# A change to a kernel

A Trainium2 kernel in raw Bass. Each change is traced through the code before it is run; then its result is given, and at the end why.

## The inputs

From the reference program:

~~~python
D_MODEL = 1024
BATCH = 1
SEQ = 512
DEPTH = 1
N_META = 16
GLA_H = 4
GLA_DK = D_MODEL // 2 // GLA_H
GLA_DV = D_MODEL // GLA_H
GLA_LR = 16
GLA_TAU = 16.0
GLA_CHUNK = 64
DSA_H = 16
DSA_DH = D_MODEL // DSA_H
DSA_Q_LORA = D_MODEL // 4
DSA_KV_LAT = D_MODEL // 8
IDX_H = 8
IDX_D = 64
TOPK_MAX = 256
QBLK = 128
ML_H = 4
ML_DK = D_MODEL // 2 // ML_H
ML_DV = D_MODEL // ML_H
ML_CONV = 4
ML_CHUNK = 64
T5_BUCKETS = 32
T5_MAX_DIST = 128
D_FF = 4 * D_MODEL
EPS = 1e-6
NEG = -1e30
COL_SPLITS = (
    GLA_H * GLA_DK, GLA_H * GLA_DK, GLA_H * GLA_DV, GLA_H * GLA_DV, GLA_LR,
    DSA_Q_LORA, DSA_KV_LAT, IDX_D, IDX_H,
    ML_H * ML_DK, ML_H * ML_DK, ML_H * ML_DV, ML_H * ML_DV, ML_H, ML_H,
    D_MODEL, D_MODEL, D_MODEL,
)
N_COLS = sum(COL_SPLITS)
kernel_name = "hybrid_gla_dsa_mlstm_trunk"
~~~

The reference program's inputs, by name, type and shape:

~~~text
x: float32 [1, 512, 1024]
meta_tokens: float32 [16, 1024]
t5_bias: float32 [32, 16]
g_pre_mix: float32 [1, 1024]
w_in: float32 [1, 1024, 9696]
b_in: float32 [1, 9696]
w_gla_a2: float32 [1, 16, 512]
b_gla_a: float32 [1, 512]
g_gla_head: float32 [1, 256]
w_br_gla: float32 [1, 1024, 1024]
g_dsa_q: float32 [1, 256]
w_dsa_uq: float32 [1, 256, 2048]
w_idx_q: float32 [1, 256, 512]
g_dsa_kv: float32 [1, 128]
w_dsa_uv: float32 [1, 16, 128, 64]
idx_ln_g: float32 [1, 64]
idx_ln_b: float32 [1, 64]
w_br_dsa: float32 [1, 1024, 1024]
ml_conv: float32 [1, 4, 1024]
ml_f_bias: float32 [1, 4]
g_ml_head: float32 [1, 256]
w_br_ml: float32 [1, 1024, 1024]
w_out: float32 [1, 1024, 1024]
g_post_mix: float32 [1, 1024]
g_pre_mlp: float32 [1, 1024]
w_up: float32 [1, 1024, 4096]
w_down: float32 [1, 4096, 1024]
g_post_mlp: float32 [1, 1024]
~~~

## The kernel

This version passes the check below. Parts that the changes do not touch are left out, as marked.

~~~python
import concourse.bass as bass
from concourse import mybir
from contextlib import ExitStack
FP32 = mybir.dt.float32
F32R = mybir.dt.float32r
BF16 = mybir.dt.bfloat16
U32 = mybir.dt.uint32
ACT = mybir.ActivationFunctionType
ALU = mybir.AluOpType
D = 1024
SEQ = 512
META = 16
# ... lines 13 to 15 left out
KT = D // P
QT = SEQ // P
HEADS = 4
DK = D // 2 // HEADS
DV = D // HEADS
DSA_H = 16
IDX_H = 8
TOPK = 128
FF = 4 * D
FT = FF // P
# ... lines 26 to 34 left out
BIAS_AT = [368, 256, 128, 0]
# ... lines 36 to 93 left out
        self.kind, self.m, self.kt, self.both, self.rhs, self.off, self.width = kind, m, kt, both, rhs, off, width
def plan():
    chunks, tiles = [], {}
    state = {"done": 0, "slot": 0, "freed": [0, 0]}
    def tile(name, use, new=0, kind="F", **k):
# ... lines 99 to 133 left out
    for m in range(2):
        feature(f"gb{m}", "w_in", C_GATE + D + m * P)
    c = chunk("w_idx_q", 0, 512, 2)
    for m in range(4):
        tile(f"iq{m}", [c], int(m == 3), kind="F", m=P, kt=2, both=False, rhs="cq", off=m * P, width=512)
# ... lines 139 to 143 left out
    def gate(name):
        m = int(name[2:])
        feature(name, "w_in", (C_MO if name[:2] == "mo" else C_GATE + D) + m * P)
# ... lines 147 to 187 left out
    for h in range(HEADS):
# ... lines 189 to 191 left out
        else:
            gates("tc", C_GATE + 2 * D, 0, 2)
        if h + 1 < HEADS:
            all_values(f"mv{h + 1}", C_MV + (h + 1) * DV)
    gates("tc", C_GATE + 2 * D, 2, 8)
    for m in range(8):
        feature(f"yc{m}", "w_br_ml", m * P, rhs="y")
    for hf in range(2):
# ... lines 200 to 207 left out
    for hf in range(2):
        for n in range(FT // 2):
            c = chunk("w_down", hf * 512, 512, 2, 2 * n)
            tile(f"down{hf}_{n}", [c], 1, kind="O")
            state["slot"] ^= 1
            state["freed"][tiles[f"down{hf}_{n}"].slot] -= 1
# ... lines 214 to 228 left out
def build(nc, a, line, scratch, rows, out):
    chunks, real, tl = plan()
    ctx = ExitStack()
    with ctx:
# ... lines 233 to 266 left out
        (table, L, PT, PTm, kvT, kvn, kvm, keep, low, psm, prec, q4, qlat, S, top8, rl, wi, stage) = region(YO, [
# ... lines 268 to 271 left out
            ("top8", [P, 8], FP32), ("rl", [P, 2, ALL], FP32), ("wi", [P, QT, IDX_H], FP32), ("stage", [P, SEQ], FP32)])
# ... lines 273 to 277 left out
        kn, hsel, qmask, wtail, qtail = region(LO, [
            ("kn", [P, ALL], FP32), ("hsel", [IDX_H, P], FP32), ("qmask", [P, META], FP32), ("wtail", [P, META], FP32),
            ("qtail", [P, IDX_H // 2 * META], FP32)])
# ... lines 281 to 286 left out
        X, Xm, grow, junk, brow, ss = region(QO, [
            ("X", [P, QT, D], FP32), ("Xm", [META, D], FP32), ("grow", [P, D], FP32), ("junk", [P, D], FP32),
# ... lines 289 to 292 left out
        (sgate, gtmp, vb, qh, kh, vh, vm, AT, ATm, sqo, rso, on, km) = region(AO, [
            ("sgate", [P, 2, SEQ], FP32), ("gtmp", [P, 2, SEQ], FP32), ("vb", [P, D], FP32),
# ... lines 295 to 297 left out
        BO = AO + (2 * SEQ * 2 + D + 2 * SEQ + 2 * ALL + 2 * QT * DV + 2 * DV + QT * SEQ + SEQ + 2 * SEQ + SEQ + 2 * SEQ + 2 * P) * 4
# ... lines 299 to 317 left out
        UO = NO + 2 * KT * SEQ * 4
        (U,) = region(UO, [("U", [P, FT, SEQ], FP32)])
        xn, dg = region(UO, [("xn", [P, QT, D], FP32), ("dg", [P, QT, P], FP32)])
        uh, ul, rrow = region(XO, [("uh", [P, 4, SEQ], F32R), ("ul", [P, 4, SEQ], F32R), ("rrow", [P, SEQ], FP32)])
        gains, jk, ssf, hres = region(UO + FT * SEQ * 4, [
            ("gains", [P, 2, D], FP32), ("jk", [P, SEQ], FP32), ("ssf", [P, 3, QT, 2], FP32),
            ("hres", [P, QT, D], FP32)])
        def gate_store(m):
            return [vh[:, 0, 0:2, :].rearrange("p a b -> p (a b)"), vh[:, 0, 2:4, :].rearrange("p a b -> p (a b)"),
                    kh[:, 0, 0:SEQ], qh[:, 0, :], vb[:, 0:SEQ], vb[:, SEQ:D], AT[:, 0, :], AT[:, 1, :]][m]
        def Ls(v):
            return L[:, v % 6, :] if v % 6 < 4 else rl[:, v % 6 - 4, :]
        GP = [ctx.enter_context(nc.psum_tensor(f"GP{i}", [P, 1024], FP32)) for i in range(2)]
        PA = [ctx.enter_context(nc.psum_tensor(f"PA{i}", [P, 1024], FP32)) for i in range(2)]
        def bank(i):
            return PA[i // 2][:, (i % 2) * SEQ:(i % 2 + 1) * SEQ]
        def halves(ps, n=P):
            return ps[0:n, :].rearrange("p (a b) -> p a b", a=2)[:, :, 0:HALF]
        def two(t, n=P):
            return t[0:n, 0:ALL].rearrange("p (a b) -> p a b", a=2)
        def accumulators(name, hf, t):
            pair = GP if hf else PA
            return pair[t // 2][:, (t % 2) * SEQ:(t % 2 + 1) * SEQ]
# ... lines 341 to 345 left out
        act_c, dve_c, pool_c = sem("act_chain"), sem("dve_chain"), sem("pool_chain")
# ... lines 347 to 376 left out
        ld_h, ld_g, tok_done, o_ss, h_ok, n_ok = sem("ld_h"), sem("ld_g"), sem("tok_done"), sem("o_ss"), sem("h_ok"), sem("n_ok")
        nt_ps, nh_ok, nl_ok = sem("nt_ps"), sem("nh_ok"), sem("nl_ok")
        h0_ss, g0_ok, dg_ok, rr_ps, rr_ok = sem("h0_ss"), sem("g0_ok"), sem("dg_ok"), sem("rr_ps"), sem("rr_ok")
        d0_ss, d0_ok = sem("d0_ss"), sem("d0_ok")
        U_ok, uh_ok, ul_ok, fin, out_done = sem("U_ok"), sem("uh_ok"), sem("ul_ok"), sem("fin"), sem("out_done")
# ... lines 382 to 384 left out
        SCORES = (QT - 1) * IDX_H
# ... lines 386 to 397 left out
        def _(sp):
# ... lines 399 to 401 left out
            for c in real:
# ... lines 403 to 417 left out
                if 6 <= c["r"] < 14:
                    sp.wait_ge(line_out, 16)
                    r_ = 16 * (c["r"] - 6)
                    sp.dma_start(scratch[r_:r_ + 16, :, 0:LINE], line.unsqueeze(0).broadcast_to([16, DSA_H, LINE])).then_inc(line_rep, 16)
# ... lines 422 to 443 left out
                if c["src"] == "w_down" and c["c0"] == 0 and c["k0"] == 0:
                    sp.wait_ge(h_ok, 2 * QT)
                    sp.dma_start(gains[:, 0, :], a["g_post_mlp"].broadcast_to([P, D])).then_inc(ld_g, 16)
            for t in range(QT):
                for hf in range(2):
                    sp.wait_ge(fin, 2 * t + hf + 1)
                    sp.dma_start(out[0, t * P:(t + 1) * P, hf * SEQ:(hf + 1) * SEQ],
                                 hres[:, t, hf * SEQ:(hf + 1) * SEQ]).then_inc(out_done, 16)
            sp.wait_ge(out_done, 16 * 2 * QT)
        @block.gpsimd
        def _(pool):
            nc.gpsimd.memset(grow[:, 0:3 * D // 4], 0.0).then_inc(grow_zero, 1)
# ... lines 456 to 479 left out
            nc.gpsimd.tensor_copy(sel[:, :].rearrange("p (h q) -> p h q", q=META),
                                  ident[0:META, 0:META].unsqueeze(1).broadcast_to([META, IDX_H, META])).then_inc(masks, 1)
            pool.wait_ge(masks, 3 + len(LEVELS))
            for c in real:
# ... lines 484 to 490 left out
                for at in range(0, n, PIECE):
                    to = min(at + PIECE, n)
                    part = nc.gpsimd.tensor_tensor(lo[:, at:to], src[:, at:to], hi[:, at:to].bitcast(FP32), ALU.subtract)
                part.then_inc(split_done, 1)
        @block.scalar
        def _(act):
            n = [0]
            def seq(ins):
                n[0] += 1
                ins.then_inc(act_c, 1)
                act.wait_ge(act_c, n[0])
            def lnexp():
                nc.scalar.preload_act_table_set("natural_log_exp_and_others")
            def inv_root(t, src, width, wait=False, add=True):
                seq(nc.scalar.activation(t, src, ACT.Ln, bias=eps[0:t.shape[0], :] if add else 0.0, scale=1.0 / width))
                return nc.scalar.activation(t, t, ACT.Exp, scale=-0.5)
# ... lines 507 to 518 left out
            def input_norm(t):
# ... lines 520 to 522 left out
                seq(nc.scalar.activation(junk[0:n_, :], src, ACT.Square, accum_out=ss[0:n_, t:t + 1]))
                inv_root(ss[0:n_, t:t + 1], ss[0:n_, t:t + 1], D, wait=True).then_inc(rs_ok, 1)
# ... lines 525 to 545 left out
            def gate_b(m):
                nc.scalar.activation(mix[:, m, :], ready(f"gb{m}")[:, 0:SEQ], ACT.Identity, bias=cc("gate", 8 + m)).then_inc(gfree[tl[f"gb{m}"].slot], 1)
            for k in range(2):
                nc.scalar.activation(cq[:, k, :], ready(f"cq{k}")[:, 0:SEQ], ACT.Identity, bias=cc("cq", k)).then_inc(gfree[tl[f"cq{k}"].slot], 1)
            whole("cq0")
            whole("cq1")
            nc.scalar.activation(sq[:, :, :], cq[:, :, :], ACT.Square).then_inc(cqsq, 1)
            nc.scalar.activation(two(ki), halves(ready("ik")), ACT.Identity, bias=cc("ik")).then_inc(gfree[tl["ik"].slot], 1)
            act.wait_ge(ssq_ps, 1)
            inv_root(rq[:, :], PA[0][:, 0:SEQ], 2 * P).then_inc(rq_ok, 1)
            nc.scalar.activation(two(small), halves(ready("small")), ACT.Identity, bias=cc("small")).then_inc(gfree[tl["small"].slot], 1)
            act.wait_ge(xc_ok, 1)
            nc.scalar.activation(sqk[:, :], xc[:, :], ACT.Square).then_inc(xcsq, 1)
            nc.scalar.activation(two(ckv), halves(ready("ckv")), ACT.Identity, bias=cc("ckv")).then_inc(gfree[tl["ckv"].slot], 1)
# ... lines 560 to 562 left out
            nc.scalar.activation(sqk[:, :], ckv[:, :], ACT.Square).then_inc(kvsq, 1)
# ... lines 564 to 572 left out
            nc.scalar.activation(wi[:, 0:QT - 1, :], PA[0][:, WIO:WIO + (QT - 1) * IDX_H].rearrange("p (t h) -> p t h", h=IDX_H),
                                 ACT.Copy, scale=IDX_H ** -0.5).then_inc(kvn_ok, 1)
            def hold_in(m):
                if m:
                    act.wait_ge(hold_out, 16 * m)
                nc.scalar.activation(stage[:, :], ready(f"mo{m}")[:, 0:SEQ], ACT.Identity, bias=cc("mo", m)).then_inc(gfree[tl[f"mo{m}"].slot], 1)
# ... lines 579 to 581 left out
            def query(h):
                nc.scalar.activation(qlat[:, h, :], ready(f"uq{h}")[:, 0:SEQ], ACT.Copy, scale=-float(P) ** -0.5).then_inc(gfree[tl[f"uq{h}"].slot], 1)
            for m in range(4):
                nc.scalar.activation(qi[:, m, :], ready(f"iq{m}")[:, 0:SEQ], ACT.Copy, scale=0.125).then_inc(gfree[tl[f"iq{m}"].slot], 1)
            for m in range(4):
                whole(f"iq{m}")
            nc.scalar.activation(qtail[:, :].rearrange("p (k q) -> p k q", q=META), qi[:, :, TILE_AT[QT]:SEQ], ACT.Copy).then_inc(qtail_ok, 1)
            for v in range(SCORES):
                r, w = TILE_ROWS[1 + v // IDX_H], TILE_KEYS[1 + v // IDX_H]
# ... lines 591 to 610 left out
            def exps(v):
# ... lines 612 to 614 left out
                nc.scalar.activation(Ls(v)[0:r, 0:w], Ls(v)[0:r, 0:w], ACT.Exp, bias=low[0:r, v:v + 1], scale=-1.0,
                                     accum_out=psm[0:r, v:v + 1]).then_inc(p_exp, 1)
            def normalised(g):
# ... lines 618 to 620 left out
                for v in (2 * g, 2 * g + 1):
                    nc.scalar.activation(Ls(v)[0:r, 0:w], Ls(v)[0:r, 0:w], ACT.Copy, scale=prec[0:r, v:v + 1]).then_inc(p_nrm_a, 1)
# ... lines 623 to 672 left out
            act.dma_start(vb[:, :], a["b_in"][0:1, C_GV:C_GV + D].broadcast_to([P, D])).then_inc(ld_a, 16)
            act.wait_ge(a2_zero, 1)
            act.dma_start(a2[32:32 + META, :], a["w_gla_a2"][0]).then_inc(ld_a, 16)
            def gate_of(h):
                ps = ready(f"gg{h}")
# ... lines 678 to 680 left out
                nc.scalar.activation(two(gch), halves(ps), ACT.Abs, bias=cc("a2", h)).then_inc(gg_a, 1)
                act.wait_ge(gg_a, h + 1)
                seq(nc.scalar.activation(gch[:, :], gch[:, :], ACT.Exp, scale=-1.0))
                nc.scalar.activation(gch[:, :], gch[:, :], ACT.Ln, bias=1.0).then_inc(gg_l, 1)
            def level(h, l):
                k = len(LEVELS) * h + l
                act.wait_ge(lv_w, k + 1)
                nc.scalar.activation(E[:, :], E[:, :], ACT.Exp, scale=1.0 / 16.0).then_inc(lv_e, 1)
            def off(h):
# ... lines 690 to 693 left out
                nc.scalar.activation(QQ[:, :], g0[:, META:ALL], ACT.Exp, scale=1.0 / 16.0).then_inc(od_e, 1)
                nc.scalar.activation(gf[:, :], g0[:, META - 1::P], ACT.Exp, scale=1.0 / 16.0).then_inc(od_e, 1)
                seq(nc.scalar.activation(gt[:, :], g0[:, META - 1::P], ACT.Copy, scale=1.0 / 16.0))
                nc.scalar.activation(KHt[:, 0:META], g0[:, 0:META], ACT.Exp, bias=gt[:, 0:1], scale=-1.0 / 16.0).then_inc(od_e, 1)
                for j in range(3):
                    nc.scalar.activation(KHt[:, META + j * P:META + (j + 1) * P], g0[:, META + j * P:META + (j + 1) * P],
                                         ACT.Exp, bias=gt[:, j + 1:j + 2], scale=-1.0 / 16.0).then_inc(od_e, 1)
# ... lines 701 to 709 left out
            def head_norm(k, src):
                nc.scalar.activation(sqo[:, :, :], src, ACT.Square).then_inc(av_sq, 1)
                act.wait_ge(av_ss, k + 1)
                inv_root(rso[:, :], bank(2), DV).then_inc(av_rs, 1)
            def raw(h, v):
                m = 2 * h + v
                ps = ready(f"gr{m}")
                if h:
                    act.wait_ge(silu_ok, 2 * h)
                nc.scalar.activation(gtmp[:, v, :], ps[:, 0:SEQ], ACT.Identity, bias=cc("gr", m)).then_inc(gfree[tl[f"gr{m}"].slot], 1)
# ... lines 720 to 726 left out
            def gate_in(name, at, m):
                ps = ready(f"{name}{m}")
                nc.scalar.activation(gate_store(m), ps[:, 0:SEQ], ACT.Identity, bias=cc("gate", at + m)).then_inc(gfree[tl[f"{name}{m}"].slot], 1)
# ... lines 730 to 781 left out
            act.dma_start(vb[:, :], a["b_in"][0:1, C_MV:C_MV + D].broadcast_to([P, D])).then_inc(ld_v, 16)
# ... lines 783 to 785 left out
            seq(nc.scalar.activation(lf, lf, ACT.Exp, scale=-1.0))
            nc.scalar.activation(lf, lf, ACT.Ln, bias=1.0).then_inc(fl_ok, 1)
            def conv_in(h, q):
                k = 2 * h + q
                ps = ready(f"m{'qk'[q]}{h}")
# ... lines 791 to 793 left out
                nc.scalar.activation(zc[:, 3:3 + ALL].rearrange("p (a b) -> p a b", a=2), halves(ps), ACT.Identity,
                                     bias=cc(f"m{'qk'[q]}", h)).then_inc(gfree[tl[f"m{'qk'[q]}{h}"].slot], 1)
# ... lines 796 to 807 left out
            def maxima(h):
# ... lines 809 to 816 left out
                nc.scalar.activation(Wt[:, :], Mt[:, :], ACT.Exp, bias=uTt[:, h:h + 1], scale=-1.0).then_inc(w_ok, 1)
            def floor_of(h):
                act.wait_ge(em_in, 16 * (h + 1))
                nc.scalar.activation(emn[:, :], emn[:, :], ACT.Exp).then_inc(em_ok, 1)
            def decay(h, j):
# ... lines 822 to 824 left out
                nc.scalar.activation(Wd[:, j % 2, 0:d], Md[:, at:at + d], ACT.Exp, bias=uT[:, j, h:h + 1], scale=-1.0).then_inc(w_ok, 1)
                if j < QT - 1:
                    nc.scalar.activation(Wd[:, j % 2, d:SEQ - at], Mb[:, at + d:SEQ], ACT.Exp, bias=uT[:, j, h:h + 1],
                                         scale=-1.0).then_inc(w_ok, 1)
# ... lines 829 to 843 left out
            def head_squares(h):
                act.wait_ge(av_ps, HEADS + h + 1)
                nc.scalar.activation(sqo[:, :, :], PA[0][:, :].rearrange("p (a b) -> p a b", a=2), ACT.Square).then_inc(av_sq, 1)
                act.wait_ge(dn_ok, h + 1)
                nc.scalar.activation(gtmp[:, 1, :], gtmp[:, 0, :], ACT.Square, scale=(2 * EPS) ** 0.5).then_inc(dn_sq, 1)
            def head_root(h):
                act.wait_ge(av_ss, HEADS + h + 1)
                inv_root(rso[:, :], bank(2), DV, add=False).then_inc(av_rs, 1)
# ... lines 852 to 892 left out
            act.dma_start(hres[:, :, :], a["x"][0].rearrange("(t p) d -> p t d", p=P)).then_inc(ld_h, 16)
            for n_, g_ in enumerate(["g_post_mix", "g_pre_mlp"]):
                act.dma_start(gains[:, n_, :], a[g_].broadcast_to([P, D])).then_inc(ld_g, 16)
# ... lines 896 to 898 left out
            def first_half(k, t, src):
                seq(nc.scalar.activation(jk[:, :], src, ACT.Square, accum_out=ssf[:, k, t, 0:1]))
                return nc.scalar.activation(ssf[:, k, t, 0:1], ssf[:, k, t, 0:1], ACT.Identity, bias=eps[:, :], scale=1.0 / D)
            def root(k, t, src):
                seq(nc.scalar.activation(jk[:, :], src, ACT.Square, accum_out=ssf[:, k, t, 1:2]))
                seq(nc.scalar.activation(ssf[:, k, t, 0:1], ssf[:, k, t, 1:2], ACT.Ln, bias=ssf[:, k, t, 0:1], scale=1.0 / D))
                return nc.scalar.activation(ssf[:, k, t, 0:1], ssf[:, k, t, 0:1], ACT.Exp, scale=-0.5)
            act.wait_ge(gemm_done, tl["out0_3"].val)
            for t in range(QT):
                first_half(0, t, accumulators("out", 0, t)).then_inc(h0_ss, 1)
            def projected(t):
                act.wait_ge(tok_done, t + 1)
                act.wait_ge(h0_ss, t + 1)
                root(0, t, accumulators("out", 1, t)).then_inc(o_ss, 1)
            def high_norm(t):
                for hf in range(2):
                    act.wait_ge(nt_ps, 2 * t + hf + 1)
                    nc.scalar.activation(nh[:, 4 * hf:4 * hf + 4, t * P:(t + 1) * P],
                                         accumulators("out", hf, t).rearrange("p (f n) -> p f n", n=P), ACT.Copy).then_inc(nh_ok, 1)
            def residual(t):
                act.wait_ge(h_ok, 2 * t + 1)
                seq(first_half(1, t, hres[:, t, 0:SEQ]))
                if t == QT - 1:
                    high_norm(t)
                act.wait_ge(h_ok, 2 * t + 2)
                seq(root(1, t, hres[:, t, SEQ:D]))
                nc.scalar.activation(dg[:, t, :], ident[:, :], ACT.Copy, scale=ssf[:, 1, t, 0:1]).then_inc(dg_ok, 1)
            projected(0)
            projected(1)
            residual(0)
            high_norm(0)
            projected(2)
# ... lines 931 to 938 stand in the diff
                if k >= 4:
                    act.wait_ge(gemm_done, tl[f"down{(k - 4) // FT}_{(k - 4) % FT // 2}"].val)
                nc.scalar.activation(uh[:, k % 4, :], U[:, k % FT, :], ACT.Copy).then_inc(uh_ok, 1)
            for m in range(FT):
                whole(f"up{m}")
                nc.scalar.activation(U[:, m, :], U[:, m, :], ACT.Square).then_inc(U_ok, 1)
                if m >= FT - 4:
                    hidden_high(m - FT + 4)
            for k in range(4, 2 * FT):
                hidden_high(k)
                if k == FT + 3:
                    for t in range(QT):
# ... lines 951 to 958 stand in the diff
            def seq(ins):
                n[0] += 1
                ins.then_inc(dve_c, 1)
                dve.wait_ge(dve_c, n[0])
            def ready(name):
                t = tl[name]
                dve.wait_ge(gemm_done, t.val)
                return GP[t.slot]
            def whole(name):
                dve.wait_ge(gfree[tl[name].slot], tl[name].freed)
            def twice(out_, meta, signal):
                nc.vector.tensor_copy(out_.rearrange("p (a b) -> p a b", a=2),
                                      meta.unsqueeze(1).broadcast_to([meta.shape[0], 2, META])).then_inc(signal, 1)
            tt, ts, stt = nc.vector.tensor_tensor, nc.vector.tensor_scalar, nc.vector.scalar_tensor_tensor
            nc.vector.memset(brow[:, :], 0.0).then_inc(row_zero, 1)
            nc.vector.memset(ones[:, :], 1.0).then_inc(ones_ok, 1)
            nc.vector.memset(grow[:, 3 * D // 4:D], 0.0).then_inc(grow_zero, 1)
# ... lines 976 to 980 left out
            def input_scaled(t):
                dve.wait_ge(rs_ok, t + 1)
                dve.wait_ge(ld_x[t], 16)
                if t == QT:
                    stt(Xm[:, :], Xm[:, :], ss[0:META, QT:QT + 1], GP[1][0:META, :], ALU.mult, ALU.mult).then_inc(xn_ok, 1)
                elif t == 0:
                    for c in (slice(0, SEQ), slice(SEQ, D)):
                        dve.wait_ge(gain_ps, 1 + c.start // SEQ)
                        ins = stt(X[:, t, c], X[:, t, c], ss[:, t:t + 1], GP[1][:, c], ALU.mult, ALU.mult)
                    ins.then_inc(xn_ok, 1)
                else:
                    stt(X[:, t, :], X[:, t, :], ss[:, t:t + 1], GP[1][:, :], ALU.mult, ALU.mult).then_inc(xn_ok, 1)
            def input_low(t):
                if t == QT:
                    dve.wait_ge(xh_ok, KT + 1)
                    tt(xl[:, :, 0:META], PA[1][:, 0:KT * META].rearrange("p (k m) -> p k m", m=META),
# ... lines 997 to 1000 left out
                for hf in range(2):
                    dve.wait_ge(xh_ok, 2 * t + hf + 1)
                    c = slice(META + t * P, META + (t + 1) * P)
                    tt(xl[:, 4 * hf:4 * hf + 4, c], bank(2 * (t % 2) + hf).rearrange("p (f n) -> p f n", n=P),
# ... lines 1005 to 1019 left out
            for k in range(2):
                seq(stt(cq[:, k, :], cq[:, k, :], cc("dq", k), rq[:, :], ALU.mult, ALU.mult))
            seq(nc.vector.tensor_copy(cqh[:, :, :], cq[:, :, :]))
            tt(cql[:, :, :], cq[:, :, :], cqh[:, :, :].bitcast(FP32), ALU.subtract).then_inc(cqs_ok, 1)
            dve.wait_ge(ssq_ps, 2)
            whole("ik")
            stt(two(xc), halves(PA[0]), -1.0 / P, two(ki), ALU.mult, ALU.add).then_inc(xc_ok, 1)
            dve.wait_ge(rk_ok, 1)
            dve.wait_ge(xc_ok, 1)
            seq(stt(kn[:, :], xc[:, :], cc("ig"), rk[:, :], ALU.mult, ALU.mult))
            ts(kn[:, :], kn[:, :], cc("ib"), None, ALU.add).then_inc(kn_ok, 1)
            dve.wait_ge(rk_ok, 2)
            stt(kvT[:, :], ckv[:, :], cc("dkv"), rk[:, :], ALU.mult, ALU.mult).then_inc(kvT_ok, 1)
            dve.wait_ge(masks, 3 + len(LEVELS))
            nc.vector.tensor_copy(hsel[:, :].rearrange("h (two k q) -> h two k q", two=2, q=META),
                                  ident[0:IDX_H, 0:IDX_H].rearrange("h (k two) -> h two k", two=2).unsqueeze(3).broadcast_to([IDX_H, 2, IDX_H // 2, META])).then_inc(tail_sel, 1)
            nc.vector.tensor_reduce(out=qmask[:, :], in_=ident[:, :].rearrange("p (m q) -> p q m", q=META),
                                    axis=mybir.AxisListType.X, op=ALU.add).then_inc(tail_sel, 1)
            dve.wait_ge(kvn_ok, 3)
            dve.wait_ge(tail_sel, 2)
            stt(wtail[:, :], PA[0][:, WTO:WTO + META], IDX_H ** -0.5, qmask[:, :], ALU.mult, ALU.mult).then_inc(wtail_ok, 1)
            def topk(i, rounds):
# ... lines 1042 to 1044 left out
                for r in rounds:
                    if r == 0:
                        seq(tt(S[0:n_, i - 1, own], S[0:n_, i - 1, own], later_neg[0:n_, META:META + n_], ALU.add))
                    if r < TOPK // 8:
                        seq(nc.vector.max(top8[0:n_, :], sc))
                        seq(nc.vector.match_replace(sc, top8[0:n_, :], sc, MARK))
                    if r == TOPK // 8:
                        seq(ts(keep[0:n_, i - 1, 0:w], sc, MARK / 2, BIG, ALU.is_gt, ALU.mult))
                        tt(keep[0:n_, i - 1, own], keep[0:n_, i - 1, own], later_big[0:n_, META:META + n_], ALU.max).then_inc(keep_ok, 1)
            order = [(t, r) for t in range(1, QT + 1) for r in range(ROUNDS)]
            beside, rest = order[:SCORES - IDX_H], order[SCORES - IDX_H:]
            for v in range(SCORES):
                i, h = 1 + v // IDX_H, v % IDX_H
# ... lines 1058 to 1061 left out
                else:
                    dve.wait_ge(sc_acc, v)
                    stt(S[0:n_, i - 1, 0:w], rl[0:n_, v % 2, 0:w], wi[0:n_, i - 1, h:h + 1], S[0:n_, i - 1, 0:w],
                        ALU.mult, ALU.add).then_inc(sc_acc, 1)
                if v >= IDX_H:
                    tile_, r = beside[v - IDX_H]
                    dve.wait_ge(sc_acc, tile_ * IDX_H)
# ... lines 1069 to 1076 left out
            def logits(v):
# ... lines 1078 to 1081 left out
                if i < QT:
                    r, w = TILE_ROWS[i], TILE_KEYS[i]
                    lg, bias = bank(v % 2)[0:r, 0:w], table[0:r, h, BIAS_AT[i]:BIAS_AT[i] + w]
                else:
                    dve.wait_ge(tail_in, 16 * DSA_H)
                    r, w = P, ALL
                    lg, bias = PA[0][:, 0:w], table4[:, h, :]
                nc.vector.tensor_tensor_reduce(out=Ls(v)[0:r, 0:w], in0=lg, in1=bias, scale=1.0, scalar=3e38, op0=ALU.add,
                                               op1=ALU.min, accum_out=low[0:r, v:v + 1]).then_inc(lg_mn, 1)
# ... lines 1091 to 1094 left out
            def normalised(g):
# ... lines 1096 to 1098 left out
                seq(nc.vector.reciprocal(prec[0:r, 2 * g:2 * g + 2], psm[0:r, 2 * g:2 * g + 2]))
# ... lines 1100 to 1121 left out
            for m in range(KT):
                dve.wait_ge(yh_b, m + 1)
                tt(yl[:, m, :], bank(m % 4), yh[:, m, :].bitcast(FP32), ALU.subtract).then_inc(yl_b, 1)
            nc.vector.memset(a2[:, :], 0.0).then_inc(a2_zero, 1)
            for m in range(KT):
                dve.wait_ge(gb_sig, m + 1)
                tt(mix[:, m, :], mix[:, m, :], ready(f"yb{m}")[:, 0:SEQ], ALU.mult).then_inc(gfree[tl[f"yb{m}"].slot], 1)
# ... lines 1129 to 1135 left out
            def values(name, h, part):
                if part < 2:
                    t = tl[f"{name}{h}{'AB'[part]}"]
                    ps = ready(f"{name}{h}{'AB'[part]}")
                    tt(vh[:, h % 2, 2 * part:2 * part + 2, :], ps[:, 0:2 * DV].rearrange("p (t n) -> p t n", t=2),
                       vb[:, h * DV:(h + 1) * DV].unsqueeze(1).broadcast_to([P, 2, DV]), ALU.add).then_inc(gfree[t.slot], 1)
                    return
                ps = ready(f"{name}{h}M")
                dve.wait_ge(f16_ok, 2)
                stt(vm[0:2 * META, h % 2, :], vb[0:2 * META, h * DV:(h + 1) * DV], first16[:, :], ps[0:2 * META, 0:DV], ALU.mult, ALU.add).then_inc(gfree[tl[f"{name}{h}M"].slot], 1)
            def q_in(h):
                ts(qh[:, h % 2, :], ready(f"gq{h}")[:, 0:SEQ], cc("gq", h), DK ** -0.5, ALU.add, ALU.mult).then_inc(gfree[tl[f"gq{h}"].slot], 1)
            def k_in(h):
                ts(two(kh[:, h % 2, :]), halves(ready(f"gk{h}")), cc("gk", h), None, ALU.add).then_inc(gfree[tl[f"gk{h}"].slot], 1)
            def forget(h):
                ps = ready(f"gg{h}")
                g0 = G[:, h % 2, :]
                dve.wait_ge(gg_l, h + 1)
                ts(two(g0), halves(ps), cc("a2", h), 0.0, ALU.add, ALU.min).then_inc(gfree[tl[f"gg{h}"].slot], 1)
            def forget_sums(h):
                g0 = G[:, h % 2, :]
                whole(f"gg{h}")
                seq(tt(gch[:, :], g0, gch[:, :], ALU.subtract))
                nc.vector.tensor_tensor_scan(g0[:, 0:META], ones[:, 0:META], gch[:, 0:META], 0.0, ALU.mult, ALU.add)
                for i in range(QT):
                    s0 = slice(META + i * P, META + (i + 1) * P)
                    ins = nc.vector.tensor_tensor_scan(g0[:, s0], ones[:, :], gch[:, s0], 0.0, ALU.mult, ALU.add)
# ... lines 1163 to 1166 left out
            def lv_write(h, l):
# ... lines 1168 to 1175 left out
                tt(E[:, 0:SEQ // 2].rearrange("p (n b) -> p n b", b=B), up, mid, ALU.subtract)
                tt(E[:, SEQ // 2:SEQ].rearrange("p (n b) -> p n b", b=B), mid, lo_, ALU.subtract).then_inc(lv_w, 1)
            def lv_mul(h, l):
# ... lines 1179 to 1186 left out
                tt(QL[:, k % 2, :].rearrange("p (n b) -> p n b", b=B), uq, E[:, 0:SEQ // 2].rearrange("p (n b) -> p n b", b=B), ALU.mult)
                if k:
                    dve.wait_ge(lv_qk, k)
                tt(lo_, lk, E[:, SEQ // 2:SEQ].rearrange("p (n b) -> p n b", b=B), ALU.mult).then_inc(lv_qk, 1)
# ... lines 1191 to 1207 left out
            def off(h):
                dve.wait_ge(od_e, 6 * h + 6)
                seq(tt(KHt[:, :], KHt[:, :], kh[:, h % 2, 0:ALL - P], ALU.mult))
                twice(km[:, h % 2, 0:2 * META], KHt[:, 0:META], km_ok)
                tt(QQ[:, :], QQ[:, :], qh[:, h % 2, :], ALU.mult).then_inc(od_q, 1)
# ... lines 1213 to 1220 left out
            def sum_squares(k):
                dve.wait_ge(av_sq, k + 1)
                tt(sqo[:, 0, :], sqo[:, 0, :], sqo[:, 1, :], ALU.add).then_inc(sum_sq, 1)
            def scaled(k, gname, src):
                dve.wait_ge(av_rs, k + 1)
                for v in range(2):
                    stt(on[:, v, :], src(v), cc(gname, v), rso[:, :], ALU.mult, ALU.mult).then_inc(on_ok, 1)
            def silus(h):
                for v in range(2):
                    m = 2 * h + v
                    dve.wait_ge(sg_ok, m + 1)
                    tt(sgate[:, v, :], gtmp[:, v, :], sgate[:, v, :], ALU.mult).then_inc(silu_ok, 1)
            def branch_out(base, h):
                dve.wait_ge(on_ok, base + 2 * h + 2)
                for v in range(2):
# ... lines 1236 to 1239 left out
                    tt(on[:, v, :], on[:, v, :], sgate[:, v, :], ALU.mult).then_inc(y_ok, 1)
            def low_parts(base, h):
                for v in range(2):
                    m = 2 * h + v
                    dve.wait_ge(ms_ok, base + m + 1)
                    tt(yl[:, m, :], on[:, v, :], yh[:, m, :].bitcast(FP32), ALU.subtract).then_inc(yl_b, 1)
# ... lines 1246 to 1298 left out
            def mixing(branch, name):
                for m in range(KT):
# ... lines 1301 to 1304 left out
                    tt(gtmp[:, m % 2, :], ready(f"{name}{m}")[:, 0:SEQ], gate_store(m), ALU.mult).then_inc(gfree[tl[f"{name}{m}"].slot], 1)
                    whole(f"{name}{m}")
                    tt(mix[:, m, :], mix[:, m, :], gtmp[:, m % 2, :], ALU.add).then_inc(mix_ok, 1)
                    if branch:
                        dve.wait_ge(ms_ok, 16 + m + 1)
                        tt(mixl[:, m, :], mix[:, m, :], mixh[:, m, :].bitcast(FP32), ALU.subtract).then_inc(yl_b, 1)
# ... lines 1311 to 1322 left out
            seq(ts(bcum, bcum, col[GR, ROWS["fb"]:ROWS["fb"] + 1], None, ALU.add))
            nc.vector.memset(fbias, 0.0).then_inc(ms_d, 1)
            dve.wait_ge(fl_ok, 1)
            seq(ts(bcum, bcum, 0.0, None, ALU.min))
            seq(tt(lf, bcum, lf, ALU.subtract))
            dve.wait_ge(M_one, 1)
            seq(nc.vector.tensor_tensor_scan(bcum, M, lf, 0.0, ALU.mult, ALU.add))
            seq(tt(u, u, bcum, ALU.subtract))
            twice(um, u[:, SEQ:ALL], u_ok)
            seq(nc.vector.tensor_tensor_scan(M, u, u, 0.0, ALU.max, ALU.max))
            stt(bcum, bcum, -1.0, M, ALU.mult, ALU.subtract).then_inc(M_ok, 1)
# ... lines 1334 to 1341 left out
            stt(later_t[:, :], later_bigT[0:2 * META, 0:META], first16[:, :], later_bigT[0:2 * META, META:2 * META], ALU.mult, ALU.add).then_inc(ml_c, 1)
            dve.wait_ge(ml_c, 3)
            dve.wait_ge(ld_v, 16)
            def conv(h, q):
# ... lines 1346 to 1351 left out
                seq(ts(cv[:, :], zc[:, 0:ALL], w(0), None, ALU.mult))
                for tap in range(1, 4):
                    ins = stt(cv[:, :], zc[:, tap:tap + ALL], w(tap), cv[:, :], ALU.mult, ALU.add)
                    if tap < 3:
                        seq(ins)
                ins.then_inc(cv_ok, 1)
            def conv_mul(h, q):
# ... lines 1359 to 1361 left out
                if q == 0:
                    stt(qh[:, h % 2, :], cv[:, META:ALL], DK ** -0.5, sgc[:, META:ALL], ALU.mult, ALU.mult).then_inc(qk_ok, 1)
                else:
                    tt(kh[:, h % 2, :], cv[:, :], sgc[:, :], ALU.mult).then_inc(qk_ok, 1)
                    dve.wait_ge(qk_ok, 2 * h + 2)
                    twice(km[:, h % 2, 0:2 * META], kh[:, h % 2, SEQ:ALL], km_ok)
            def masked(h):
                dve.wait_ge(mb_ok, 16 * (h + 1))
                tt(Md[:, :], Mb[:, :], later[:, :], ALU.add)
                tt(Mt[:, :], Mb[0:2 * META, SEQ - META:SEQ], later_t[:, :], ALU.add).then_inc(md_ok, 1)
            def weights_of(h, j):
# ... lines 1373 to 1377 left out
                tt(AT[:, j, 0:w], b[:, 0:w], Wd[:, j % 2, 0:w], ALU.mult).then_inc(at_ok, 1)
                if j == QT - 1:
                    tt(ATt[0:2 * META, :], b[0:2 * META, SEQ - META:SEQ], Wt[:, :], ALU.mult).then_inc(at_ok, 1)
            def denominator(h):
                dve.wait_ge(av_ps, HEADS + h + 1)
                dve.wait_ge(em_ok, h + 1)
                seq(tt(gtmp[:, 0, :], bank(3), emn[:, :], ALU.max))
                stt(gtmp[:, 0, :], bank(3), -1.0, gtmp[:, 0, :], ALU.mult, ALU.max).then_inc(dn_ok, 1)
            def head_sums(h):
                dve.wait_ge(av_sq, HEADS + h + 1)
                seq(tt(sqo[:, 0, :], sqo[:, 0, :], sqo[:, 1, :], ALU.add))
                dve.wait_ge(dn_sq, h + 1)
                stt(sqo[:, 0, :], gtmp[:, 1, :], BIG, sqo[:, 0, :], ALU.min, ALU.add).then_inc(sum_sq, 1)
# ... lines 1391 to 1424 left out
                        values("mv", h + 1, part)
            head_scaled(HEADS - 1)
            branch_out(8, HEADS - 1)
            low_parts(8, HEADS - 1)
            mixing(1, "yc")
            dve.wait_ge(ld_h, 16)
            dve.wait_ge(ld_g, 32)
            def add_to_residual(name, t, k, signal):
                for hf in range(2):
                    c = slice(hf * SEQ, (hf + 1) * SEQ)
                    seq(stt(xn[:, t, c], accumulators(name, hf, t), ssf[:, k, t, 0:1], gains[:, 0, c], ALU.mult, ALU.mult))
                    tt(hres[:, t, c], hres[:, t, c], xn[:, t, c], ALU.add).then_inc(signal, 1)
# ... lines 1437 to 1446 stand in the diff
                    else:
                        seq(stt(ps, ps, ssf[:, 0, t, 0:1], gains[:, 0, c], ALU.mult, ALU.mult))
                        tt(hres[:, t, c], ps, hres[:, t, c], ALU.add).then_inc(h_ok, 1)
                    dve.wait_ge(h_ok, 2 * t + hf + 1)
                    tt(xn[:, t, c], hres[:, t, c], gains[:, 1, c], ALU.mult).then_inc(n_ok, 1)
            def low_norm(t):
                for hf in range(2):
                    dve.wait_ge(nh_ok, 2 * t + hf + 1)
                    c = slice(t * P, (t + 1) * P)
                    tt(nl[:, 4 * hf:4 * hf + 4, c], accumulators("out", hf, t).rearrange("p (f n) -> p f n", n=P),
                       nh[:, 4 * hf:4 * hf + 4, c].bitcast(FP32), ALU.subtract).then_inc(nl_ok, 1)
            for t in range(QT):
                first_gained(t)
            residual_scaled(0)
            residual_scaled(1)
# ... lines 1462 to 1469 stand in the diff
            dve.wait_ge(rr_ok, 1)
            def hidden_low(k):
                dve.wait_ge(U_ok, k % FT + 1)
                dve.wait_ge(uh_ok, k + 1)
                tt(ul[:, k % 4, :], U[:, k % FT, :], uh[:, k % 4, :].bitcast(FP32), ALU.subtract).then_inc(ul_ok, 1)
            for m in range(FT):
                ps = ready(f"up{m}")
                stt(U[:, m, :], ps[:, 0:SEQ], 0.0, rrow[:, :], ALU.max, ALU.mult).then_inc(gfree[tl[f"up{m}"].slot], 1)
                if m >= FT - 4:
                    hidden_low(m - FT + 4)
            for k in range(4, 2 * FT):
                hidden_low(k)
                if k == FT + 8:
                    dve.wait_ge(ld_g, 48)
                    for t in range(QT):
                        dve.wait_ge(d0_ss, t + 1)
                        ps = accumulators("down", 0, t)
# ... lines 1487 to 1497 stand in the diff
            def rhs(kind, k):
                if kind == "x":
                    return xh[:, k, META:ALL], xl[:, k, META:ALL]
                h_, l_ = {"cq": (cqh, cql), "y": (yh, yl), "n": (nh, nl)}[kind]
                return h_[:, k, :], l_[:, k, :]
            def gemm(name, part=None):
                t = tl[name]
                ks = range(t.kt) if part is None else range(*part) if isinstance(part, tuple) else range(part * t.kt // 2, (part + 1) * t.kt // 2)
                if part != 1 and ks[0] == 0:
                    if t.need:
                        pe.wait_ge(gfree[t.slot], t.need)
                    for c in t.chunks:
                        pe.wait_ge(split_done, chunks[c]["r"] + 1)
                ps = GP[t.slot]
                if t.kind == "F":
                    s0 = chunks[t.chunks[0]]["hl"]
                    for k in ks:
                        w = slice(k * t.width + t.off, k * t.width + t.off + t.m)
                        ah, al = rhs(t.rhs, k)
                        for p_, (wt, av, hx) in enumerate([(whi, ah, xh), (whi, al, xl), (wlo, ah, xh)]):
                            st, sp_ = (k == 0 and p_ == 0), (k == t.kt - 1 and p_ == 2)
                            if t.both:
                                for b in range(2):
                                    ins = mm(ps[0:t.m, b * SEQ:b * SEQ + HALF], wt[:, s0, w],
                                             hx[:, k, b * HALF:(b + 1) * HALF], start=st, stop=sp_)
                            else:
                                ins = mm(ps[0:t.m, 0:SEQ], wt[:, s0, w], av, start=st, stop=sp_)
                elif t.kind in ("V", "VM", "VT"):
                    s0 = chunks[t.chunks[0]]["hl"]
                    if t.kind != "V":
                        for k in range(KT):
                            w = slice(k * P, (k + 1) * P)
                            mm(ps[0:2 * META, 0:DV], xm[:, k, :], whi[:, s0:s0 + 2, w], start=(k == 0), stop=False)
                            ins = mm(ps[0:2 * META, 0:DV], xm[:, k, :], wlo[:, s0:s0 + 2, w], start=False, stop=(k == KT - 1))
                    tokens = [] if t.kind != "V" else [0, 1] if part is None else [part]
                    first = 0 if name[0] == "m" else META
                    for i in tokens:
                        tok = slice(first + (t.off + i) * P, first + (t.off + i + 1) * P)
                        o_ = ps[:, i * DV:(i + 1) * DV]
# ... lines 1537 to 1540 left out
                else:
                    h = int(name[2:])
                    for b in range(2):
                        ins = mm(ps[:, b * SEQ:b * SEQ + HALF], a2[:, h * DK:(h + 1) * DK], small[:, b * HALF:(b + 1) * HALF],
# ... lines 1545 to 1547 left out
            def token_gemm(name, n, hf, parts, tiles=range(QT), last=False):
# ... lines 1549 to 1551 left out
                for k in range(2):
                    ah, al = parts(k)
                    for i in tiles:
                        for p_, (av, wt) in enumerate([(ah, whi), (ah, wlo), (al, whi)]):
                            ins = mm(accumulators(name, hf, i), av[:, i * P:(i + 1) * P], wt[:, c["hl"], k * SEQ:(k + 1) * SEQ],
# ... lines 1557 to 1576 left out
            for c in (slice(0, SEQ), slice(SEQ, D)):
# ... lines 1578 to 1610 left out
            def summed(ps, src):
                for b in range(2):
                    ins = mm(ps[:, b * SEQ:b * SEQ + HALF], ones[:, :], src[:, b * HALF:(b + 1) * HALF], start=True, stop=True)
                ins.then_inc(ssq_ps, 1)
            def evacuated(*names):
                for nm in names:
                    pe.wait_ge(gfree[tl[nm].slot], tl[nm].freed)
# ... lines 1618 to 1637 left out
            evacuated("ik")
# ... lines 1639 to 1651 left out
            evacuated("small")
            for t in range(QT):
                nc.tensor.transpose(PA[0][:, t * P:(t + 1) * P], kvT[:, t * P:(t + 1) * P], ident[:, :])
                if t < QT - 1:
                    nc.tensor.transpose(PA[0][:, WIO + t * IDX_H:WIO + (t + 1) * IDX_H],
                                        small[0:IDX_H, (t + 1) * P:(t + 2) * P], ident[0:IDX_H, 0:IDX_H])
            pe.wait_ge(tail_sel, 1)
            mm(PA[0][:, WTO:WTO + META], hsel[:, :], small[0:IDX_H, SEQ:ALL], start=True, stop=True)
            nc.tensor.transpose(PA[0][0:META, QT * P:(QT + 1) * P], kvT[:, QT * P:ALL], ident[:, :]).then_inc(kvn_ps, 1)
            pe.wait_ge(cqs_ok, 1)
            for m in range(4):
                gemm(f"iq{m}")
            pe.wait_ge(kn_ok, 1)
# ... lines 1665 to 1675 stand in the diff
                mm(PA[v % 2][0:n_, 0:w], qi[r, h // 2, TILE_AT[i]:TILE_AT[i] + n_],
                   kn[r, 0:w], start=True, stop=True).then_inc(sc_ps, 1)
                for name in SCORE_FILL.get(v, []):
                    gemm(name)
            pe.wait_ge(sc_rl, SCORES - 1)
            pe.wait_ge(qtail_ok, 1)
            for c in (slice(0, SEQ), slice(SEQ, ALL)):
                for s_ in range(2):
                    r = slice(64 * s_, 64 * s_ + 64)
                    ins = mm(PA[0][r, c], qtail[r, :], kn[r, c], start=True, stop=True)
            ins.then_inc(tw_ps, 1)
            for name in TAIL_FILL:
# ... lines 1688 to 1713 left out
            evacuated("uq0")
            logits(0)
            gemm("uq3")
            evacuated("uq1")
            logits(1)
            gemm(GROUP_FILL[0], (0, 2))
            evacuated(*[f"uq{h}" for h in range(2, DSA_H)])
# ... lines 1721 to 1816 left out
            for h in range(HEADS):
# ... lines 1818 to 1822 left out
                evacuated(f"gq{h}", f"gk{h}")
# ... lines 1824 to 1854 left out
                evacuated(f"gv{h}A", f"gv{h}B", f"gv{h}M")
# ... lines 1856 to 1890 left out
            for h in range(HEADS):
# ... lines 1892 to 1913 left out
                evacuated(f"mv{h}A", f"mv{h}B", f"mv{h}M")
# ... lines 1915 to 1918 left out
                nxt("mvB")
                nxt("mvM")
            squares(2 * HEADS - 1)
            for m in range(5, KT):
                gemm(f"tc{m}")
            pe.wait_ge(yl_b, 3 * KT)
            for m in range(KT):
                gemm(f"yc{m}")
            def mixed(n_):
                return lambda k: (mixh[:, 2 * n_ + k, :], mixl[:, 2 * n_ + k, :])
            pe.wait_ge(on_ok, 4 * HEADS)
            for n_ in range(4):
# ... lines 1931 to 1938 stand in the diff
                                                  xn[:, t, (4 * hf + f) * P:(4 * hf + f + 1) * P], ident[:, :])
                        if t == QT - 2 and hf == 0 and f == 0:
                            ins.then_inc(gemm_done, 1)
                    ins.then_inc(nt_ps, 1)
            def half(name, hf):
                t = tl[name]
                s0 = chunks[t.chunks[0]]["hl"]
                pe.wait_ge(gfree[t.slot], t.need)
# ... lines 1947 to 1952 stand in the diff
                return ins
            for t in range(QT):
                for n_ in range(4):
                    ins = token_gemm("out", n_, 1, mixed(n_), tiles=[t])
                    if t == QT - 1 and n_ < 3:
                        ins.then_inc(gemm_done, 1)
                    if t >= 2 and n_ == 1:
                        transposed(t - 2)
                ins.then_inc(tok_done, 1)
            pe.wait_ge(tok_done, QT)
# ... lines 1963 to 1972 stand in the diff
                ins = mm(accumulators("out", 0, 0)[:, t * P:(t + 1) * P], ones[:, :], dg[:, t, :], start=True, stop=True)
            ins.then_inc(rr_ps, 1)
            half("up1", 1).then_inc(gemm_done, 1)
            for m in range(2, FT):
                gemm(f"up{m}")
            def hidden(n_):
                return lambda k: (uh[:, (2 * n_ + k) % 4, :], ul[:, (2 * n_ + k) % 4, :])
            for n_ in range(FT // 2):
                pe.wait_ge(ul_ok, 2 * n_ + 2)
                token_gemm("down", n_, 0, hidden(n_), last=True)
            evacuated(f"up{FT - 1}", f"up{FT - 2}")
            for n_ in range(FT // 2 - 2):
                pe.wait_ge(ul_ok, FT + 2 * n_ + 2)
                token_gemm("down", n_, 1, hidden(n_), last=True)
            for t, n_ in [(0, 0), (1, 0), (0, 1), (1, 1), (2, 0), (2, 1), (3, 0), (3, 1)]:
                pe.wait_ge(ul_ok, 2 * FT - 2 + 2 * n_)
                ins = token_gemm("down", FT // 2 - 2 + n_, 1, hidden(FT // 2 - 2 + n_), tiles=[t])
                if n_:
                    ins.then_inc(tok_done, 1)
# ... lines 1992 to 2003 left out
def kernel(**inputs):
# ... lines 2005 to 2019 left out
    out = nc.dram_tensor("out_h", (1, SEQ, D), FP32, kind="ExternalOutput").ap()
# ... lines 2021 to 2023 left out
~~~

## The check

Each version is built for the chip and then run in the instruction-level simulator with its race detector on. The run must end, and the outputs must be finite and agree with the reference within bounds. A version can fail by a data race, a semaphore race, a deadlock, NaN or inf, wrong values, a read of memory that it has not written, or a refusal by the build. The simulator fills memory that was never written with NaN and refuses most reads of bytes that still belong to an earlier tile.

## Change 1, to the kernel above

~~~diff
--- before.py
+++ after.py
@@ -931,8 +931,8 @@
             residual(1)
             high_norm(1)
             projected(3)
+            high_norm(2)
             residual(2)
-            high_norm(2)
             residual(3)
             def hidden_high(k):
                 act.wait_ge(U_ok, k % FT + 1)
@@ -951,8 +951,10 @@
                         first_half(2, t, accumulators("down", 0, t)).then_inc(d0_ss, 1)
             for t in range(QT):
                 act.wait_ge(tok_done, QT + t + 1)
-                act.wait_ge(d0_ss, t + 1)
-                root(2, t, accumulators("down", 1, t)).then_inc(o_ss, 1)
+                nc.scalar.activation(jk[:, :], accumulators("down", 1, t), ACT.Square, accum_out=ssf[:, 2, t, 1:2]).then_inc(d0_ss, 1)
+                act.wait_ge(d0_ss, QT + t + 1)
+                seq(nc.scalar.activation(ssf[:, 2, t, 0:1], ssf[:, 2, t, 1:2], ACT.Ln, bias=ssf[:, 2, t, 0:1], scale=1.0 / D))
+                nc.scalar.activation(ssf[:, 2, t, 0:1], ssf[:, 2, t, 0:1], ACT.Exp, scale=-0.5).then_inc(o_ss, 1)
         @block.vector
         def _(dve):
             n = [0]
@@ -1437,10 +1439,10 @@
             def first_gained(t):
                 dve.wait_ge(h0_ss, t + 1)
                 tt(accumulators("out", 0, t), accumulators("out", 0, t), gains[:, 0, 0:SEQ], ALU.mult).then_inc(g0_ok, 1)
-            def residual_scaled(t):
+            def residual_scaled(t, which=range(2)):
                 dve.wait_ge(o_ss, t + 1)
                 dve.wait_ge(g0_ok, t + 1)
-                for hf in range(2):
+                for hf in which:
                     c, ps = slice(hf * SEQ, (hf + 1) * SEQ), accumulators("out", hf, t)
                     if hf == 0:
                         stt(hres[:, t, c], ps, ssf[:, 0, t, 0:1], hres[:, t, c], ALU.mult, ALU.add).then_inc(h_ok, 1)
@@ -1462,8 +1464,9 @@
             low_norm(0)
             residual_scaled(2)
             low_norm(1)
-            residual_scaled(3)
+            residual_scaled(3, [0])
             low_norm(2)
+            residual_scaled(3, [1])
             low_norm(3)
             dve.wait_ge(rr_ps, 1)
             nc.vector.tensor_copy(rrow[:, :], accumulators("out", 0, 0)).then_inc(rr_ok, 1)
@@ -1487,11 +1490,12 @@
                         tt(ps, ps, gains[:, 0, 0:SEQ], ALU.mult).then_inc(d0_ok, 1)
             dve.wait_ge(d0_ok, QT)
             for t in range(QT):
+                dve.wait_ge(d0_ss, QT + t + 1)
+                r_ = ssf[:, 2, t, 0:1]
+                seq(tt(xn[:, t, 0:SEQ], accumulators("down", 1, t), gains[:, 0, SEQ:D], ALU.mult))
                 dve.wait_ge(o_ss, QT + t + 1)
-                ps, r_ = accumulators("down", 1, t), ssf[:, 2, t, 0:1]
                 stt(hres[:, t, 0:SEQ], accumulators("down", 0, t), r_, hres[:, t, 0:SEQ], ALU.mult, ALU.add).then_inc(fin, 1)
-                seq(stt(ps, ps, r_, gains[:, 0, SEQ:D], ALU.mult, ALU.mult))
-                tt(hres[:, t, SEQ:D], ps, hres[:, t, SEQ:D], ALU.add).then_inc(fin, 1)
+                stt(hres[:, t, SEQ:D], xn[:, t, 0:SEQ], r_, hres[:, t, SEQ:D], ALU.mult, ALU.add).then_inc(fin, 1)
         @block.tensor
         def _(pe):
             mm = nc.tensor.matmul
@@ -1665,11 +1669,11 @@
             pe.wait_ge(kvn_ok, 3)
             pe.wait_ge(wtail_ok, 1)
             pe.wait_ge(rk_ok, 2)
-            for m in range(4):
-                evacuated(f"iq{m}")
             for v in range(SCORES):
                 i, h = 1 + v // IDX_H, v % IDX_H
                 n_, w = TILE_ROWS[i], TILE_KEYS[i]
+                if v < IDX_H and v % 2 == 0:
+                    evacuated(f"iq{v // 2}")
                 if v >= 2:
                     pe.wait_ge(sc_rl, v - 1)
                 r = slice(64 * (h % 2), 64 * (h % 2) + 64)
@@ -1931,8 +1935,8 @@
                 pe.wait_ge(yl_b, 3 * KT + 2 * n_ + 2)
                 token_gemm("out", n_, 0, mixed(n_), last=True)
             evacuated("yc6", "yc7")
-            def transposed(t):
-                for hf in range(2):
+            def transposed(t, which=range(2)):
+                for hf in which:
                     pe.wait_ge(n_ok, 2 * t + hf + 1)
                     for f in range(4):
                         ins = nc.tensor.transpose(accumulators("out", hf, t)[:, f * P:(f + 1) * P],
@@ -1947,6 +1951,8 @@
                 pe.wait_ge(split_done, chunks[t.chunks[0]]["r"] + 1)
                 tok = slice(hf * 2 * P, (hf + 1) * 2 * P)
                 for k in range(KT):
+                    if hf and k == KT // 2:
+                        pe.wait_ge(nl_ok, 8)
                     for p_, (wt, xx) in enumerate([(whi, nh), (whi, nl), (wlo, nh)]):
                         ins = mm(GP[t.slot][:, tok], wt[:, s0, k * P:(k + 1) * P], xx[:, k, tok],
                                  start=(hf == 0 and k == 0 and p_ == 0), stop=(hf == 1 and k == KT - 1 and p_ == 2))
@@ -1963,10 +1969,11 @@
             transposed(2)
             pe.wait_ge(nl_ok, 4)
             half("up0", 0)
-            transposed(3)
+            transposed(3, [0])
             pe.wait_ge(nl_ok, 6)
             half("up1", 0)
-            pe.wait_ge(nl_ok, 8)
+            transposed(3, [1])
+            pe.wait_ge(nl_ok, 7)
             half("up0", 1).then_inc(gemm_done, 1)
             pe.wait_ge(dg_ok, QT)
             for t in range(QT):
~~~

### Trace

1. Hunks in order.
 - ACT: `high_norm(2)` moves ahead of `residual(2)`; nt_ps, nh_ok, h_ok.
 - ACT tail: the Square now increments d0_ss and waits for `QT + t + 1`; Ln and Exp are written out; jk, ssf, o_ss.
 - DVE: `residual_scaled` takes `which`; h_ok, n_ok.
 - DVE: `residual_scaled(3)` is split around `low_norm(2)`.
 - DVE tail: a product goes to `xn[:, t, 0:SEQ]` after d0_ss; r_ is applied later; fin.
 - PE scores: iq evacuation waits move into the loop; gfree, qi.
 - PE: `transposed` takes `which`; nt_ps.
 - PE `half`: a wait for nl_ok 8 at k=4 when hf=1.
 - PE: `transposed(3)` is split, and nl_ok 8 becomes 7.

2. ACT order. Does `high_norm(2)` before `residual(2)` close a cycle? It waits for nt_ps 5 and 6, from PE `transposed(2)`, which needs n_ok 5 and 6. Those come from DVE `residual_scaled(2)`, which needs o_ss 3 and g0_ok 3. ACT issued `projected(2)` earlier and nothing there needs `residual(2)`. DVE `low_norm(1)` needs nh_ok 4 from `high_norm(1)`, also earlier. No cycle. `residual(2)` then waits for h_ok 5 and 6, already due from the same DVE call.

3. Full walk of the t=3 chain.
 - PE: `transposed(2)`, nl_ok 4, up0 half 0, `transposed(3,[0])` (n_ok 7), nl_ok 6, up1 half 0, `transposed(3,[1])` (n_ok 8), nl_ok 7, up0 half 1.
 - DVE: scaled(3,[0]) needs o_ss 4 and gives h_ok 7, n_ok 7. `low_norm(2)` needs nh_ok 5, 6 and gives nl_ok 5, 6. Scaled(3,[1]) gives h_ok 8, n_ok 8. `low_norm(3)` needs nh_ok 7, 8.
 - ACT: `high_norm(2)` gives nh_ok 5, 6; `residual(2)`; `residual(3)` waits for h_ok 7, then `high_norm(3)` waits for nt_ps 7, 8, then h_ok 8.
 PE reaches nt_ps 8 after nl_ok 6, and nl_ok 6 does not need scaled(3,[1]). DVE then supplies n_ok 8 without waiting for `high_norm(3)`. Every wait has an earlier supplier.

4. Counts. With `[0]` and then `[1]`, hf is still the real index, so `2 * t + hf + 1` gives 7 and 8. Each n_ok, h_ok and nt_ps increment comes once, in the same sequence. The gemm_done increment inside `transposed` is for `t == QT - 2`, untouched by the t=3 split. It closes.

5. PSUM banks. `accumulators("out", 1, t)` is GP[t//2], bank t%2; hf 0 uses PA. `half` writes `GP[t.slot][:, tok]`, the first bank of a GP tensor. Could up1 half 0 destroy data now that `transposed(3,[1])` comes after it? For t=3, hf=1 the bank is GP[1][:, 512:1024], the second bank, so neither half touches it. If up1 is in GP[1], its first bank held t=2, consumed by nl_ok 6. If up0 is in GP[0], its bank held t=0, consumed by nl_ok 2. The plan line that gives the slots is left out, but the diff neither changes a slot nor moves half 0 before an old nl_ok wait. DVE scaled(3,[1]) can overlap up1 half 0 only in a different bank.

6. Accumulation bits. `start` is true only for hf=0, k=0, p_=0. Between up1's halves the transposes of t=3, hf=1 intervene. The Trainium skill's PSUM page says the clear covers the 2 KiB bank of the output and the written quadrants only. The transposes are in bank 1, the partial sum is in bank 0, so the partial sum is kept.

7. Half 1 with nl_ok 7. It reads tokens 256:512, that is t=2 and 3. k=0..3 read `nh` and `nl` rows 0:4, written by hf=0: nl_ok 5 for t=2 and 7 for t=3. k=4..7 read rows 4:8, needing 6 and 8. At k=4 the new line waits for 8. `nh` is covered because `low_norm` waited for nh_ok 7 or 8 first. With PE stopped at k=4, `transposed(3,[1])` is already issued, so `high_norm(3)` and `low_norm(3)` can finish. For hf=0 the condition is false and nl_ok 4 or 6 covers tokens 0:256.

8. Reuse after. U aliases xn and dg at UO. DVE writes U[:, 0] only after up0's gemm_done, rr_ok and so rr_ps. PE's transposes of xn precede those on its in-order matmul stream, and the dg reads end in rr_ps. The weaker wait does not expose xn. The rr matmul writes PA[0] bank 0, whose t=0 data was consumed by nl_ok 1.

9. Scores. At v=0, 2, 4, 6 PE waits for iq0, iq1, iq2, iq3; the operand is `qi[r, h // 2, ...]` with h=v for v<8. v=0,1 read qi 0; v=6,7 read qi 3; v=8 onward has all four. ACT writes of qi 1 while PE reads qi 0 are disjoint bytes. Could the score matmuls reach PA early? kvn_ok 3, wtail_ok 1 and rk_ok 2 remain ahead of the loop. Could a `SCORE_FILL` gemm overwrite an unevacuated iq tile? `gemm` itself waits for `gfree[t.slot]` at `t.need`. A fill's own evacuation follows that wait, so it cannot fake an older count. The fill list is left out, but any name passes through that wait.

10. ACT tail. `act.wait_ge(d0_ss, t + 1)` was one order between `first_half`'s Identity and Ln's bias read; the `seq` on `root`'s Square gave it too. d0_ss has 4 increments from `first_half`, then one per Square. At t=0 the wait is for 5, the total issued; at t=3 it is 8, again the total. It can pass only when every increment has arrived, the four Identity ones included. So Ln sees both ssf columns, and jk is finished before the next Square. Ln is still under `seq`, ahead of Exp.

11. d0_ss as a semaphore. DVE's earlier waits are for 1..4. All increments are from ScalarE, whose queue the skill calls strict FIFO, and the fifth comes after tok_done 5. That needs ul_ok 2*FT, because PE issues the final group's `n_=1` matmuls after it, and DVE passed its k == FT+8 waits before issuing those. No wait can be met by a wrong increment.

12. DVE tail, PSUM. `tt(xn[:, t, 0:SEQ], accumulators("down", 1, t), ...)` follows d0_ss 5+t, so ACT's Square of that bank is done and, through tok_done, so is PE. At the same time ACT may square bank t+1, a different bank. One PSUM input and one SBUF input are legal.

13. DVE tail, SBUF. xn is [P, 4, 1024] at UO, so xn[:, t, 0:512] is U[:, 2t, :], U rows 0, 2, 4, 6. Is U still being read? The last reads of row 6 are `hidden_high(FT + 6)` and `hidden_low(FT + 6)`. DVE waited for uh_ok up to 2*FT, covering ACT. Its own `hidden_low` results were waited for through ul_ok by PE before tok_done 5, which leads to d0_ss 5. PE reads uh and ul here, not U. No overlap remains.

14. The later `stt` reads xn after `seq`, r_ after o_ss 5+t and hres of its own half. The product (ps*gain)*r_+hres equals the old value up to rounding. The column-0 `stt` increments fin first, so fin 2t+1 means hf 0 and 2t+2 means hf 1, as SP expects. Gains were reloaded before ld_g 48, which DVE waited for at k == FT+8. xn and hres both start at partition 0.

15. Weighing. No fault was found. The riskiest new access is the write of xn over U in the tail, closed by `dve.wait_ge(d0_ss, QT + t + 1)` together with DVE's uh_ok waits. The next is up0 half 1 starting at nl_ok 7, closed by the wait for 8 at `k == KT // 2`. The forecast is that the version runs to its end with right values.

Verdict before the run: it passes the check (chance of passing: 90 in 100).

### Result

The version passed the check. It also gave the right result on a Trainium2 chip.

## Why change 1 passed

A near version failed with a data race:

~~~text
PsumBankConflict: PSUM bank conflict (core 0): Activation READ(GP0) and the earlier DVE READ(GP0) both use PSUM bank 0, partitions 0-31, and nothing orders them: the earlier instruction is DVE instruction #1011 and engine Activation is only synchronized with DVE instructions through #1010.
Prior Instruction I-5806 : DVE TensorTensor wait:S[tok_done]>=5 out=[dt.float32@xn_set:[[4096, 128], [1, 512]]] in=[dt.float32@GP0_set:[[1024, 128], [1, 512]], dt.float32@gains_set+512:[[2048, 128], [1, 512]]] op=AluOpType.mult  update:S[dve_chain]++1
[cut]
~~~

From that version to this one:

~~~diff
--- before.py
+++ after.py
@@ -952,6 +952,8 @@
             for t in range(QT):
                 act.wait_ge(tok_done, QT + t + 1)
-                act.wait_ge(d0_ss, t + 1)
-                root(2, t, accumulators("down", 1, t)).then_inc(o_ss, 1)
+                nc.scalar.activation(jk[:, :], accumulators("down", 1, t), ACT.Square, accum_out=ssf[:, 2, t, 1:2]).then_inc(d0_ss, 1)
+                act.wait_ge(d0_ss, QT + t + 1)
+                seq(nc.scalar.activation(ssf[:, 2, t, 0:1], ssf[:, 2, t, 1:2], ACT.Ln, bias=ssf[:, 2, t, 0:1], scale=1.0 / D))
+                nc.scalar.activation(ssf[:, 2, t, 0:1], ssf[:, 2, t, 0:1], ACT.Exp, scale=-0.5).then_inc(o_ss, 1)
         @block.vector
         def _(dve):
@@ -1489,5 +1491,5 @@
             dve.wait_ge(d0_ok, QT)
             for t in range(QT):
-                dve.wait_ge(tok_done, QT + t + 1)
+                dve.wait_ge(d0_ss, QT + t + 1)
                 r_ = ssf[:, 2, t, 0:1]
                 seq(tt(xn[:, t, 0:SEQ], accumulators("down", 1, t), gains[:, 0, SEQ:D], ALU.mult))
~~~

The easiest place to break was the tail, where VectorE now reads `accumulators("down", 1, t)` for a product before the root is ready, and ScalarE squares the same PSUM bank. In the near version both engines started from tok_done: `dve.wait_ge(tok_done, QT + t + 1)` gave the DVE read of GP0 (wait `tok_done>=5`), and ScalarE's Square, inside `root`, waited for tok_done and for d0_ss of `first_half`. Nothing ordered the two reads, and the message names both on PSUM bank 0, partitions 0-31.

Here the Square itself carries `.then_inc(d0_ss, 1)` and the product follows `dve.wait_ge(d0_ss, QT + t + 1)`, 5 at t=0 and 8 at t=3. Those are the totals of increments issued by then, so the Square has finished its read. ScalarE's next Square goes to another bank.

The rule, that two engines may not touch one bank and quadrant unordered, reads against reads included, comes from the Trainium skill's PSUM page, and the message agrees. In the kernel before the change the DVE reads of that bank followed o_ss, which ScalarE raised after its Square.

The trace in hindsight. The forecast was right. Step 12 decided it: the product "follows d0_ss 5+t, so ACT's Square of that bank is done". Step 15 named the same wait, but for xn over U; the near run shows that the bank was the sharper risk. Step 11 holds: tok_done 5 needs ul_ok 2*FT, since 2 * FT - 2 + 2 = 2*FT for n_=1, and "DVE passed its k == FT+8 waits before issuing those" follows from the order of the DVE code. Steps 5 and 9 rested on left-out slots and on the left-out `SCORE_FILL`; the pass settles both in the simulator, and the chip run gave right values.

To carry over. When a second engine starts reading a PSUM bank earlier than before, check that its wait is on the other reader's completion and not only on the matmul's, since two unordered reads of one bank and quadrant collide.
